# A change to a kernel

A Trainium2 kernel in raw Bass. Each change is traced through the code before it is run; then its result is given, and at the end why.

## The inputs

From the reference program:

~~~python
D_MODEL = 1024
BATCH = 1
SEQ = 512
DEPTH = 1
HEAD_DIM = 64
BRANCH_W = D_MODEL // 4
N_BRANCH = 4
N_HEADS = BRANCH_W // HEAD_DIM
SC_K = 3
SB_BLOCK = 128
SSM_GROUPS = 2
SSM_STATE = 64
SSM_CONV_K = 4
SSM_CHUNK = 256
SSM_CONV_DIM = BRANCH_W + 2 * SSM_GROUPS * SSM_STATE
MOBA_BLOCK = 256
MOBA_TOPK = 3
MOBA_QCHUNK = 128
SEQ_MULTIPLE = 256
FFN_HIDDEN = ((8 * D_MODEL + 3 * 256 - 1) // (3 * 256)) * 256
RMS_EPS = 1e-6
W_A_IN = 3 * BRANCH_W
W_B_IN = 3 * BRANCH_W
W_C_IN = BRANCH_W + SSM_CONV_DIM + N_HEADS
W_D_IN = 3 * BRANCH_W
W_G_IN = N_BRANCH * D_MODEL
IN_SPLITS = [W_A_IN, W_A_IN + W_B_IN, W_A_IN + W_B_IN + W_C_IN,
             W_A_IN + W_B_IN + W_C_IN + W_D_IN]
N_IN = W_A_IN + W_B_IN + W_C_IN + W_D_IN + W_G_IN
CHUNK = 64
EPS = 1e-6
ATT_HEADS = 16
ATT_KV_HEADS = 2
ATT_GROUP = ATT_HEADS // ATT_KV_HEADS
ATT_WIDTH = ATT_HEADS * HEAD_DIM
KV_WIDTH = ATT_KV_HEADS * HEAD_DIM
WINDOW = 128
WINDOW_CHUNKS = WINDOW // CHUNK
ROPE_THETA = 500000.0
def setup_inputs(seed=0):
    out = dict(first_inputs(seed))
    for name, value in second_inputs(seed + 1).items():
        if name != "x":
            out[name + "_2"] = value
    return out
def setup_inputs(seed=0):
    import zlib
    import numpy as np
    out = dict(_drawn_inputs(seed))
    spreads = {}
    factors = {'ssm_conv_b': 4.486,
     'ssm_norm_g': 6.155,
     'norm2_g': 4.616,
     'final_g': 2.75,
     'norm_g_2': 3.039,
     'b_merge_2': 24.563,
     'att_sinks_2': 64.0,
     'sg_b_2': 2.889,
     'sg_ln_g_2': 8.0,
     'sg_ln_b_2': 28.96}
    for name, (base, spread) in spreads.items():
        noise = np.random.default_rng([zlib.crc32(name.encode()), seed]).standard_normal(out[name].shape)
        drawn = base * np.exp(spread * noise) if base else spread * noise
        out[name] = __import__('jax').numpy.asarray(drawn.astype(out[name].dtype))
    for name, factor in factors.items():
        out[name] = (out[name] * factor).astype(out[name].dtype)
    return out
~~~

## The kernel

This version passes the check below. Parts that the changes do not touch are left out, as marked.

~~~python
import numpy as np
import concourse.bass as bass
from concourse import mybir
from contextlib import ExitStack
from dataclasses import dataclass
SEQ, DM = 512, 1024
P = 128
KD = DM // P
TT = SEQ // P
HEADS, DH = 4, 64
BW = HEADS * DH
FFN = 2816
# ... lines 13 to 17 left out
HALF = SEQ // 2
# ... lines 19 to 55 left out
def build_program(nc, x, par, cst1, cst2a, w_in, w_branch, w_o, w_gu, w_down, w_in2, sg_w, sg_b, ln_g,
# ... lines 57 to 62 left out
    with ctx:
# ... lines 64 to 67 left out
        def sem(name):
            if name not in sems:
                sems[name] = ctx.enter_context(nc.semaphore(name))
            return sems[name]
# ... lines 72 to 78 left out
        hh = place("hh", [P, KD, SEQ], 76, f32r)
        hl = place("hl", [P, KD, SEQ], 92, f32r)
# ... lines 81 to 83 left out
        sml = place("sml", [P, 256], 113)
        R = place("R", [P, SEQ], 114)
        Z0 = 116.0
        xtm = place("xtm", [P, TT, DM], Z0)
# ... lines 88 to 117 left out
        sqjunk = place("sqjunk", [P, DM], T0)
# ... lines 119 to 137 left out
        t_sum = [place(f"t_sum{i}", [P, 4, HALF], at) for i, at in enumerate((48, 52, 56, Z0 + 32))]
        t_lo = [place(f"t_lo{i}", [P, 4, HALF], at, f32r) for i, at in enumerate((48, 52, 56, Z0 + 32))]
# ... lines 140 to 148 left out
        lng = place("lng", [P, DM], Z0 + 68)
        lnb = place("lnb", [P, DM], Z0 + 72)
# ... lines 151 to 154 left out
        vg = place("vg", [P, TT, DM], Z0 + 32)
# ... lines 156 to 171 left out
        y2h, y2l = hh, hl
# ... lines 173 to 185 left out
        o_sum = [place(f"o_sum{i}", [P, 4, HALF], Z0 + at) for i, at in enumerate((80, 96, 64))]
        o_lo = [place(f"o_lo{i}", [P, 4, HALF], Z0 + at, f32r) for i, at in enumerate((80, 96, 64))]
        blk_v = [place(f"blk_v{i}", [P, 4, 512], Z0 + 32 + 8 * i) for i in range(2)]
        blk_v_lo = [place(f"blk_v_lo{i}", [P, 4, 512], Z0 + 32 + 8 * i, f32r) for i in range(2)]
        blk_a = [place(f"blk_a{i}", [P, 2, 512], Z0 + at) for i, at in enumerate((92, 100))]
        blk_a_lo = [place(f"blk_a_lo{i}", [P, 2, 512], Z0 + at, f32r) for i, at in enumerate((92, 100))]
# ... lines 192 to 195 left out
        blk_b = [place(f"blk_b{i}", [P, 2, 512], Z0 + at) for i, at in enumerate((64, 68, 90, 94))]
        q_hi = place("q_hi", [P, 4, 512], Z0, f32r)
        x_hi = [place(f"x_hi{i}", [P, 4, 512], Z0 + at, f32r) for i, at in enumerate((84, 72))]
        xr = [place(f"xr{t}", [P, DM], Z0 + 16 + 4 * t) for t in range(4)]
        fg2b = place("fg2b", [P, DM], Z0 + 68)
        sq_junk = place("sq_junk", [P, 512], Z0 + 104)
# ... lines 202 to 212 left out
        ss = sml[:, 0:4]
        rcol = sml[:, 4:8]
        dtv = sml[:, 8:24]
        dta = sml[:, 24:40]
        dts = sml[:, 40:56]
        dts2 = sml[:, 56:72]
        dtq = sml[:, 72:88]
        adt = sml[:, 88:104]
        adt_past = sml[:, 40:52]
        acs = sml[:, 104:120]
        ealog = sml[:, 120:124]
        fgng = sml[:, 124:132]
        mmx = sml[:, 132:136]
        mnm = sml[:, 136:140]
        mls = sml[:, 140:144]
        mrl = sml[:, 144:148]
        wnm = sml[:, 148:156]
        wls = sml[:, 156:164]
        wsum = sml[:, 72:88]
        wmx = sml[:, 8:72].rearrange("p (m h e i) -> p m h e i", m=8, h=2, e=2)
        ln_sum = sml[:, 172:176]
        ln_neg = sml[:, 176:180]
        ln_sq = sml[:, 180:184]
# ... lines 236 to 241 stand in the diff
        M = [mix01[:, 0:512], mix01[:, 512:1024]] + [ctx.enter_context(nc.psum_tensor(f"mix{i}", [P, 512], f32)) for i in (2, 3)]
        SQ0, SQ1, SQ2 = M[0:2], M[0:2], M[2:4]
        TURN = (M[0], M[1], M[2], M[3], G[1], G[2], G[3], M[0])
        STEPS = KD * TT
        W_AT = ((12,), (4, 20), (12,), (4, 20))
        W_END = STEPS + 5
        w_score = mix01[:, :].rearrange("p (h e c) -> p h e c", h=2, e=2)
        def w_min(v):
            return wnm[:, 4 * (v % 2):4 * (v % 2) + 4].rearrange("p (h e) -> p h e", h=2)
        def w_sums(v):
            return wsum[:, 8 * (v % 2):8 * (v % 2) + 8].rearrange("p (h e i) -> p h e i", h=2, e=2)
        def w_total(v):
            return wls[:, 4 * (v % 2):4 * (v % 2) + 4].rearrange("p (h e) -> p h e", h=2)
        def w_from(s):
            return P if s % TT == 0 else 0
# ... lines 257 to 264 left out
        def head_rows(h):
            return slice(64 * (h % 2), 64 * (h % 2) + 64)
# ... lines 267 to 298 left out
        T_END = tiles_before(N_UNITS)
        SEVEN = []
# ... lines 301 to 308 left out
        HIDDEN = [group("hidden", n0 + (0 if f else 2), part - (0 if f else 2)) for f, (n0, part, h0) in enumerate(ffn_units)]
# ... lines 310 to 365 left out
        L_P1, L_P5, L_P2, L_P3, L_P7, L_P6, L_P4 = range(7)
        R2, R3 = n_o2 % 2, (n_o2 + 1) % 2
        whole = lambda t: [t[:, 0:2, :], t[:, 2:4, :]]
        BLOCK = {L_P1: whole(blk_v[0]), L_P5: [a[:, :, :] for a in blk_a], L_P2: whole(wide(raw, R3)), L_P3: whole(wide(raw, R2)),
                 L_P7: whole(blk_v[1]), L_P6: whole(blk_q), L_P4: whole(blk_w[R3])}
        LOW = {L_P1: whole(blk_v_lo[0]), L_P5: [a[:, :, :] for a in blk_a_lo], L_P2: whole(blk_r_lo[R3]), L_P3: whole(blk_r_lo[R2]),
               L_P7: whole(blk_v_lo[1]), L_P6: whole(blk_q_lo), L_P4: whole(wide(wlo, R3))}
        HIGH = {L_P1: x_hi[0], L_P5: wide(whi, R2), L_P2: wide(wlo, R2), L_P3: wide(whi, R3), L_P7: x_hi[1], L_P6: q_hi, L_P4: x_hi[0]}
        HIGH_AT = {i: 5 * len(SEVEN) + 1 + n for n, i in enumerate((L_P1, L_P7, L_P5, L_P2, L_P3, L_P4, L_P6))}
        LOW_AT = {L_P1: ("s3_lo", len(SEVEN) + 1), L_P7: ("s3_lo", len(SEVEN) + 2), L_P2: ("s3_lo", len(SEVEN) + 3), L_P4: ("s3_lo", len(SEVEN) + 4),
                  L_P5: ("s_lo", 3 * len(SEVEN) + 1), L_P3: ("s_lo", 3 * len(SEVEN) + 2), L_P6: ("s_lo", 3 * len(SEVEN) + 3)}
        B1, B2 = M[0:2], M[2:4]
        B3, B4 = [[bank_of(T_END + 2 * i + t) for t in range(2)] for i in range(2)]
        TURN_BANK = B4 + B1
        TURNS = ((2, 0), (2, 1), (0, 0), (0, 1), (1, 0), (1, 1), (3, 0), (3, 1))
        N_SEVEN = len(SEVEN)
        C_END = SEVEN[-1].c0 + sums_of(SEVEN[-1].kind)
        p1_s, p5_s = (lambda t: blk_v[0][:, t, :]), (lambda t: blk_v[0][:, 2 + t, :])
        def kept(m):
            return slice(0, HALF if m < 4 else SEQ)
        K_GROUPS = (slice(0, 2), slice(2, 4))
        def later(ks):
            return slice(4 + ks.start, 4 + ks.stop)
# ... lines 389 to 394 left out
        def _(sp):
# ... lines 396 to 398 left out
            def load(n, src, dst=None):
                sp.dma_start(raw[:, n % 2] if dst is None else dst, src).then_inc(sem(f"raw_in{n % 2}"), 16)
# ... lines 401 to 416 left out
            for n, c in enumerate(a_cols):
                if n >= 1:
                    slot_free(n)
                    if c is None:
                        for i, cv in enumerate((IN_VD, IN_VB)):
# ... lines 422 to 433 left out
            def stream(n0, count, sources):
                with sp.Fori(0, count // 2) as i:
                    for j in range(2):
# ... lines 437 to 441 left out
                        for src, dst in parts:
                            sp.dma_start(dst, src).then_inc(sem(f"raw_in{slot}"), 16)
            def tiles_of(w, c0, k0=0, k=KD, dst=raw, at=0):
                return lambda u, slot: (cols(w, u * UC + c0, UC, k0, k), dst[:, slot, at:at + k])
# ... lines 446 to 451 left out
            for q, br in enumerate(ORDER[:2]):
                for u in range(4):
                    n = n_b0 + 4 * q + u
                    slot_free(n)
                    load(n, cols(w_in, IN_G + br * DM + u * UC, UC))
# ... lines 457 to 465 left out
            for q, br in enumerate(ORDER[2:], 2):
                stream(n_b0 + 4 * q, 4, both(tiles_of(w_in, IN_G + br * DM), tiles_of(w_branch[br], 0, 0, 2, raw_b)))
            stream(n_c0, 4, both(tiles_of(w_o, 0)))
            sp.wait_ge(sem("tile_done"), tiles_before(n_c0))
            for f, (n0, part, h0) in enumerate(ffn_units):
# ... lines 471 to 475 left out
                if f < len(FFN_PARTS) - 1:
# ... lines 477 to 480 left out
                    for i, (k0, side) in enumerate(((0, 0), (0, 1), (4, 1), (4, 0))):
# ... lines 482 to 500 left out
            def stream_pairs(n0, first, second):
                with sp.Fori(0, 4) as p:
                    for j, (w, c0) in enumerate((first, second)):
# ... lines 504 to 513 left out
            for p in range(4):
                for j, c0 in enumerate((I2_Q, I2_ZA)):
# ... lines 516 to 557 left out
            for t, h, done, count in ((2, 0, "out_dve", 1), (2, 1, "out_act", 1), (3, 0, "out_dve", 2), (3, 1, "out_act", 2),
                                      (0, 0, "row_pre", 15), (0, 1, "out_dve", 3), (1, 0, "out_act", 3), (1, 1, "out_dve", 4)):
                sp.wait_ge(sem(done), count)
                sp.dma_start(out[t * P:(t + 1) * P, h * 512:(h + 1) * 512], xr[t][:, h * 512:(h + 1) * 512]).then_inc(sem("o_out"), 16)
            sp.wait_ge(sem("o_out"), 256)
        @block.gpsimd
        def _(pool):
# ... lines 565 to 616 left out
            def seven_group(units, after):
# ... lines 618 to 624 left out
                for u, nx in zip(units, units[1:] + [None]):
                    third_rest(u)
                    if nx:
                        if u.i:
                            pool.wait_ge(sem("c_sum"), u.c0)
# ... lines 630 to 638 left out
            for f, (n0, part, h0) in enumerate(ffn_units):
# ... lines 640 to 646 left out
            def block_rest(i):
                pool.wait_ge(sem("s_hi"), HIGH_AT[i])
                for k in range(4):
                    h, c = k // 2, k % 2
                    last = nc.gpsimd.tensor_tensor(LOW[i][h][:, c, :], BLOCK[i][h][:, c, :], as_f32(HIGH[i][:, k, :]), sub)
# ... lines 652 to 661 left out
            def add_rows(t, h, kept_product, op):
                o = xr[t][:, h * 512:(h + 1) * 512]
# ... lines 664 to 677 left out
            block_rest(L_P4)
            pool.wait_ge(sem("c2_in"), 80)
            for t, h, count in ((1, 0, 2), (0, 0, 2), (2, 1, 4), (3, 1, 6)):
                pool.wait_ge(sem("row_sq"), count)
                o = xr[t][:, h * 512:(h + 1) * 512]
                tt(o, o, fg2b[:, h * 512:(h + 1) * 512], mult).then_inc(sem("row_pre"), 1)
            pool.wait_ge(sem("R2"), 4)
            pool.wait_ge(sem("row_pre"), 12)
            o = xr[0][:, 0:512]
            tt(o, o, rcol[:, 0:1].broadcast_to((P, 512)), mult).then_inc(sem("row_pre"), 1)
# ... lines 688 to 692 left out
        for h in range(HEADS):
            for slots, st in (((25 + 2 * h, 26 + 2 * h, 27 + 2 * h), "mo"), ((34 + 3 * h, 36 + 3 * h, 37 + 3 * h), "st")):
                for i, at in enumerate(slots):
# ... lines 696 to 705 left out
        def _(pe):
            mm = nc.tensor.matmul
            def gemm_fm(T, n, s, xh, xl, kts, col, first, whi_=whi, wlo_=wlo, hooks=None, ready=None):
# ... lines 709 to 716 left out
                for k in range(kts):
# ... lines 718 to 720 left out
                    mm(bank[:, :], w, xh[:, k, :], start=(k == 0), stop=False)
                    mm(bank[:, :], w, xl[:, k, :], start=False, stop=False)
# ... lines 723 to 726 left out
                for k in range(kts):
                    last = mm(bank[:, :], wlo_[:, s, k, col:col + P], xh[:, k, :], start=False, stop=(k == kts - 1))
# ... lines 729 to 731 left out
            def wide_unit(n, half, T0, hook):
                s = n % 2
                for t in range(TT):
                    o, tok = bank_of(T0 + t)[:, :], slice(t * P, (t + 1) * P)
# ... lines 736 to 739 left out
                    for i in range(4):
                        w = whi[:, s, 2 * i:2 * i + 2, :].rearrange("p a c -> p (a c)")
                        mm(o, hh[:, 4 * half + i, tok], w, start=(half == 0 and i == 0), stop=False)
                        mm(o, hl[:, 4 * half + i, tok], w, start=False, stop=False)
                    if t == 0:
                        pe.wait_ge(sem("lo_done"), 2 * n + 2)
                    for i in range(4):
                        w = wlo[:, s, 2 * i:2 * i + 2, :].rearrange("p a c -> p (a c)")
                        last = mm(o, hh[:, 4 * half + i, tok], w, start=False, stop=(half == 1 and i == 3))
# ... lines 749 to 753 left out
            def unit_fm(n, xh=hh, xl=hl, kts=KD, after=None, hooks=None, ready=None):
                for j in range(2):
                    gemm_fm(tiles_before(n) + j, n, n % 2, xh, xl, kts, j * P, j == 0, hooks=None if j else hooks,
# ... lines 757 to 759 left out
            def unit_last_k(n, xh, xl, kts, ready, between=None, between_at=0, hooks=None):
                last_k, s = kts - 1, n % 2
                tiles = [(bank_of(tiles_before(n) + j), j * P) for j in range(2)]
                for j, (bank, col) in enumerate(tiles):
# ... lines 764 to 766 left out
                    for k in range(last_k):
# ... lines 768 to 770 left out
                        mm(bank[:, :], w, xh[:, k, :], start=(k == 0), stop=False)
                        mm(bank[:, :], w, xl[:, k, :], start=False, stop=False)
# ... lines 773 to 775 left out
                    for k in range(last_k):
                        mm(bank[:, :], wlo[:, s, k, col:col + P], xh[:, k, :], start=False, stop=False)
                    if between and j == between_at:
                        between()
                pe.wait_ge(sem(ready[0]), ready[1] + kts)
                for bank, col in tiles:
                    w = whi[:, s, last_k, col:col + P]
                    mm(bank[:, :], w, xh[:, last_k, :], start=False, stop=False)
                    mm(bank[:, :], w, xl[:, last_k, :], start=False, stop=False)
                    mm(bank[:, :], wlo[:, s, last_k, col:col + P], xh[:, last_k, :], start=False, stop=True).then_inc(sem("tile_done"), 1)
# ... lines 786 to 792 left out
            def first_tile():
# ... lines 794 to 806 left out
                for k in range(KD):
# ... lines 808 to 814 left out
                    for i in {KD - 2: range(0, 4), KD - 1: range(4, KD - 1)}.get(k, ()):
                        mm(bank[:, :], wlo[:, 0, i, 0:P], hh[:, i, :], start=False, stop=False)
                    pe.wait_ge(sem("h_lo"), k + 1)
                    mm(bank[:, :], whi[:, 0, k, 0:P], hh[:, k, :], start=(k == 0), stop=False)
                    mm(bank[:, :], whi[:, 0, k, 0:P], hl[:, k, :], start=False, stop=False)
                mm(bank[:, :], wlo[:, 0, KD - 1, 0:P], hh[:, KD - 1, :], start=False, stop=True).then_inc(sem("tile_done"), 1)
# ... lines 821 to 903 left out
            def attend(bank, v, probs, h, done):
                for n, (a, w) in enumerate(REG):
# ... lines 906 to 913 left out
                last.then_inc(sem(done), 1)
# ... lines 915 to 948 left out
            for n in range(N_A):
                def after(j, n=n):
                    if n == 1 and j == 0:
                        pe.wait_ge(sem("c1_in"), 16)
                        pe.wait_ge(sem("x_kept"), KD - 4)
                        pe.wait_ge(sem("rcol"), 1)
                        for t in range(TT):
                            last = nc.tensor.transpose(M[0][:, t * P:(t + 1) * P], rcol[:, t:t + 1].broadcast_to((P, P)), ident)
# ... lines 957 to 960 left out
                elif n == 0:
                    first_tile()
                    gemm_fm(1, 0, 0, hh, hl, KD, P, True)
                else:
                    unit_fm(n, after=after)
            for i in range(N_B):
# ... lines 967 to 969 left out
                for j in range(2):
                    T = tiles_before(n) + 2 * j
                    gemm_fm(T, n, s, hh, hl, KD, j * P, j == 0)
# ... lines 973 to 979 left out
            def seven_products(u, x, ready):
                n, w, T = u.n, u.w, u.T
                left, right = slice(0, HALF), slice(HALF, SEQ)
                x_a12, x_s2, w_a22, w_s4 = (right, left, left, right) if u.kind == "hidden" else (left, right, right, left)
# ... lines 984 to 1003 left out
                else:
                    pe.wait_ge(sem("c_sum"), SEVEN[w - 1].c0 + 1)
# ... lines 1006 to 1015 left out
                product(bank(u, Z)[:, right], S3, 5).then_inc(sem("tile_done"), 1)
                pe.wait_ge(sem("s_lo"), 3 * w + 3)
                product(bank(u, W)[:, w_s4], S4, 2).then_inc(sem("tile_done"), 1)
            def after_seven(u):
                pe.wait_ge(sem("p1_read"), u.w + 1)
                pe.wait_ge(sem("c_sum"), u.c0 + 1)
            def normed(xi, k):
                if xi < 3:
                    kt, tok = ((k, slice(0, HALF)), (k + 4, slice(0, HALF)), (k + 4, slice(HALF, SEQ)))[xi]
                    return hh[:, kt, tok], hl[:, kt, tok]
                return t_hi[:, xi - 3, k, :], t_lo[xi - 3][:, k, :]
            for f, (n0, part, h0) in enumerate(ffn_units):
                if f == 0:
# ... lines 1029 to 1033 left out
                    unit_last_k(n0, hh, hl, KD, ("h_lo", KD), sum_rows)
# ... lines 1035 to 1045 left out
            unit_last_k(n_e0, hh, hl, KD, ("h_lo", 2 * KD))
# ... lines 1047 to 1060 left out
            def w_scores(v):
# ... lines 1062 to 1069 left out
                for e in range(2):
                    for i in range(2):
# ... lines 1072 to 1074 left out
                        for h in range(2):
                            r = slice(64 * h, 64 * h + 64)
# ... lines 1077 to 1112 left out
            for p in range(4):
                n = n_qz + 2 * p
                for u in range(2):
                    for j in range(2):
                        gemm_fm(tiles_before(n + u) + j, n + u, (n + u) % 2, hh, hl, KD, j * P, j == 0,
# ... lines 1118 to 1126 left out
            def normed_2(xi, k):
                if xi < 3:
                    kt, tok = ((k, slice(0, HALF)), (k + 4, slice(0, HALF)), (k + 4, slice(HALF, SEQ)))[xi]
                    return hh[:, kt, tok], hl[:, kt, tok]
                if xi == 6:
                    return hh[:, k, HALF:], hl[:, k, HALF:]
# ... lines 1133 to 1148 left out
                seven_products(u, normed_2, made if u.first else {})
                if second_of(u)[0] == "u":
                    mixing(second_of(u)[1])
            after_seven(SECOND[-1])
            pe.wait_ge(sem("sg_lo"), KD)
            for p in range(4):
                unit_fm(n_gs + 4 + p, sgh, sgl)
            def turn_input(i):
                t, h = TURNS[i]
                if i < 2:
                    pe.wait_ge(sem("tile_free"), T_END)
                elif i < 4:
                    pe.wait_ge(sem("p1_read"), N_SEVEN + i - 1)
                else:
                    pe.wait_ge(sem("o_copied"), i - 3)
# ... lines 1164 to 1173 stand in the diff
                        mm(banks[t][:, :], xl[:, k, tok], high[:, k, :], start=False, stop=False)
                    if t == 0:
                        pe.wait_ge(sem(LOW_AT[i][0]), LOW_AT[i][1])
                    for k in range(4):
                        last = mm(banks[t][:, :], xh[:, k, tok], LOW[i][k // 2][:, k % 2, :], start=False, stop=(k == 3))
# ... lines 1179 to 1184 stand in the diff
            pe.wait_ge(sem("y2_lo"), 4)
            last_product(L_P1, B1, hh[:, 0:4, left], hl[:, 0:4, left])
            turn_pair(0)()
            pe.wait_ge(sem("t_lo"), 13)
            last_product(L_P5, B2, u_hi[:, 0], o_lo[0], turn_pair(2))
            turn_pair(4)()
            pe.wait_ge(sem("y2_lo"), KD)
            last_product(L_P2, B3, hh[:, 4:8, left], hl[:, 4:8, left], turn_pair(6))
            pe.wait_ge(sem("o_copied"), 6)
            last_product(L_P3, B4, hh[:, 4:8, right], hl[:, 4:8, right])
            pe.wait_ge(sem("t_lo"), 19)
            pe.wait_ge(sem("o_copied"), 8)
            last_product(L_P7, B1, u_hi[:, 2], o_lo[2])
# ... lines 1198 to 1204 stand in the diff
            def split(n, i=0):
                if n >= N_UNITS:
                    return
                act.wait_ge(sem(f"raw_in{n % 2}"), 32 * i + raw_count(n))
                if n in FIRST_HALF:
                    act.wait_ge(sem("half_done"), FIRST_HALF.index(n) + 1)
                elif n >= 2:
                    act.wait_ge(sem("tile_done"), 4 * i + tiles_before(n - 1))
                s = n % 2
                a = lambda t: t[:, s].rearrange("p k c -> p (k c)")
                if n_b0 <= n < n_c0:
                    fn(a(whi_b), a(raw_b), ACT.Copy)
                fn(a(whi), a(raw), ACT.Copy).then_inc(sem("hi_done"), 1)
            links = [0]
            def link(ins):
                links[0] += 1
                ins.then_inc(sem("act_link"), 1)
                act.wait_ge(sem("act_link"), links[0])
            def rsqrt(dst, mean_of, n):
                link(fn(dst, mean_of, ACT.Ln, scale=1.0 / n, bias=pcol("eps", 0)))
                return fn(dst, dst, ACT.Exp, scale=-0.5)
            def sigmoid(dst, src, scale=1.0):
                return fn(dst, src, ACT.Tanh, scale=scale)
# ... lines 1228 to 1231 left out
            for m in range(KD):
# ... lines 1233 to 1237 left out
                fn(hh[:, m, :], TURN[m][:, :], ACT.Copy, scale=pcol("g1", m)).then_inc(sem("h_hi"), 1)
# ... lines 1239 to 1244 left out
            for t in range(TT):
                if t >= 1:
                    act.wait_ge(sem("ss"), t)
                fn(sqjunk[:, :], xtm[:, t, :], ACT.Square, accum_out=ss[:, t:t + 1]).then_inc(sem("ss"), 1)
            act.wait_ge(sem("ss"), TT)
            rsqrt(rcol, ss, DM).then_inc(sem("rcol"), 1)
            fn(ealog, pcol("alog", 0, 4), ACT.Exp).then_inc(sem("rcol"), 1)
            act.preload_act_table_set(EXP_TANH)
            def st_dtT():
                act.wait_ge(sem("dt_abs"), 1)
                fn(dta, dta, ACT.Exp, scale=-1.0).then_inc(sem("dt_exp"), 1)
# ... lines 1256 to 1262 left out
            def st_mh1(h):
                act.wait_ge(sem("seg"), h + 1)
                fn(dec[:, :], dec[:, :], ACT.Exp).then_inc(sem("decay"), 1)
# ... lines 1266 to 1272 left out
            def st_mo1(h):
# ... lines 1274 to 1276 left out
                for c in range(TT):
                    b, o = QBANK[c]
                    a, w = QREG[c]
                    last = fn(mp[:, a:a + w], M[b][:, o:o + w], ACT.Exp, bias=mnm[:, c:c + 1], accum_out=mls[:, c:c + 1])
# ... lines 1281 to 1290 left out
            def out_hi(bank, done, dst, name, h):
                act.wait_ge(sem(done), h + 1)
                for part, acc in halves(bank, dst[head_rows(h), h // 2, :]):
# ... lines 1294 to 1297 left out
            def st_st1(h):
# ... lines 1299 to 1308 left out
                fn(stl[:, :], stl[:, :], ACT.Exp, scale=-1.0).then_inc(sem("st_act"), 1)
                act.wait_ge(sem("st_act"), 4 * h + 2)
                fn(stl[:, :], stl[:, :], ACT.Ln, bias=1.0).then_inc(sem("st_act"), 1)
                act.preload_act_table_set(EXP_TANH)
                act.wait_ge(sem("st_vec"), 3 * h + 3)
                fn(stl[:, :], stl[:, :], ACT.Exp).then_inc(sem("st_act"), 1)
# ... lines 1315 to 1328 left out
            def st_mh2(h):
                if h % 2:
                    act.wait_ge(sem("y_mid"), h // 2 + 1)
                    fn(msqh[:, h // 2, :], sz[:, h // 2, :], ACT.Square).then_inc(sem("y_sq"), 1)
                    fn(msq[:, h // 2, :], sz[:, h // 2, :], ACT.Square).then_inc(sem("y_sq"), 1)
# ... lines 1334 to 1354 left out
            for i in range(N_B):
                n = n_b0 + i
                for j in range(2):
# ... lines 1358 to 1362 left out
                    if i // 4 == 3:
                        m = t - 24
                        act.wait_ge(sem("m_sum"), m + 1)
                        fn(mh[:, m, :], merged[:, m, :], ACT.Copy, scale=0.5).then_inc(sem("m_hi"), 1)
                    run_mix(stages, 24 + t)
            for p in range(4):
                for j in range(2):
# ... lines 1370 to 1375 left out
                    fn(hh[:, m, :], xT[:, m, :], ACT.Copy, scale=pcol("g2", m)).then_inc(sem("h_hi"), 1)
                    fn(SQ0[m % 2][:, :], xT[:, m, :], ACT.Square).then_inc(sem("sq12"), 1)
                    fn(hn[:, m, :], xT[:, m, :], ACT.Copy, scale=pcol("g2", m)).then_inc(sem("hn"), 1)
# ... lines 1379 to 1381 left out
            rsqrt(R[:, :], M[0][:, :], DM).then_inc(sem("R2"), 1)
# ... lines 1383 to 1424 left out
            def first_product(u):
                act.wait_ge(sem("part_ps"), 5 * u.w + 1)
                if u.w:
                    act.wait_ge(sem("c_sum"), SEVEN[u.w - 1].c0 + 1)
                dst = p1_t if u.kind == "hidden" else p1_u
                fn(dst[:, :], bank(u, Y)[:, 0:HALF], ACT.Copy).then_inc(sem("p1_read"), 1)
# ... lines 1431 to 1464 left out
            def gate_silu(u):
                act.wait_ge(sem("c_sum"), u.c0 + 3)
# ... lines 1467 to 1471 left out
            for f, (n0, part, h0) in enumerate(ffn_units):
# ... lines 1473 to 1494 left out
                for m in range(KD):
# ... lines 1496 to 1499 left out
                    fn(hh[:, m, :], xT[:, m, :], ACT.Copy, scale=fgng[:, m:m + 1]).then_inc(sem("h_hi"), 1)
                    if m % 2 and m < KD - 1:
                        split(n + 2)
                    fn(SQ1[m % 2][:, :], xT[:, m, :], ACT.Square)
                    fn(SQ2[m % 2][:, :], xT[:, m, :], ACT.Square, scale=pcol("fg", m)).then_inc(sem("sq12"), 1)
# ... lines 1505 to 1507 left out
            link(fn(r1[:, :], M[0][:, :], ACT.Ln, scale=1.0 / DM, bias=pcol("eps", 0)))
            fn(r2[:, :], r1[:, :], ACT.Exp, scale=-1.0).then_inc(sem("rms12"), 1)
            act.wait_ge(sem("rms12"), 1)
            fn(r1[:, :], r1[:, :], ACT.Exp, scale=-0.5).then_inc(sem("rms12"), 1)
            act.wait_ge(sem("n3_var"), 1)
            rsqrt(r2[:, :], r2[:, :], DM).then_inc(sem("rms12"), 1)
# ... lines 1514 to 1520 left out
            def w_exp(v):
                act.wait_ge(sem("w_nm"), v + 1)
                for e in range(2):
# ... lines 1524 to 1526 left out
                    for h in range(2):
                        last = fn(wp[:, s % 3, h, w_from(s):], w_score[:, h, e, w_from(s):], ACT.Exp,
                                  bias=w_min(v)[:, h, e:e + 1], accum_out=w_sums(v)[:, h, e, 0:1])
                last.then_inc(sem("w_read"), 1)
                for h in range(2):
                    last = fn(w_sums(v)[:, h, :, 1], w_min(v)[:, h, :], ACT.Exp, bias=pcol("sink", 2 * (v // 2) + h))
# ... lines 1533 to 1581 left out
            for t in range(TT):
                act.wait_ge(sem("tile_free"), tiles_before(n_vs + 4))
                fn(vg[:, t, :], vg[:, t, :], ACT.Gelu, accum_out=ln_sum[:, t:t + 1]).then_inc(sem("vs_act"), 1)
            act.wait_ge(sem("ln_var"), 1)
            for t in range(TT):
                if t:
                    act.wait_ge(sem("vs_act"), TT + t)
                fn(mix01[:, :], vg[:, t, :], ACT.Square, bias=ln_neg[:, t:t + 1], accum_out=ln_sq[:, t:t + 1]).then_inc(sem("vs_act"), 1)
# ... lines 1590 to 1602 left out
            for high, src in zip(quadrants(hh), quadrants(hn2)):
                fn(high, src, ACT.Copy).then_inc(sem("t_hi"), 1)
# ... lines 1605 to 1614 left out
            def second_act(u):
                kind, p = second_of(u)
                for j in range(2):
# ... lines 1618 to 1622 left out
                    else:
                        g = tiles2(out_of(u))[:, j, :]
                        fn(g, g, ACT.Sigmoid, bias=pcol("bm", (8 if kind == "g" else 0) + 2 * p + j)).then_inc(sem("gm_act"), 1)
# ... lines 1626 to 1637 left out
            def keep_input(i):
                t, h = TURNS[i]
                act.wait_ge(sem("o_ps"), i + 1)
                fn(xr[t][:, h * 512:(h + 1) * 512], TURN_BANK[i % 4][:, :], ACT.Copy).then_inc(sem("o_copied"), 1)
            def block_high(i):
                for h in range(2):
                    last = fn(HIGH[i][:, 2 * h:2 * h + 2, :], BLOCK[i][h], ACT.Copy)
                last.then_inc(sem("s_hi"), 1)
            def first_high(g):
                act.wait_ge(sem("t_made"), 7 + g)
                fn(u_hi[:, 0, 2 * g:2 * g + 2], o_sum[0][:, 2 * g:2 * g + 2], ACT.Copy).then_inc(sem("t_hi"), 1)
            def sum_highs(g):
                ks = K_GROUPS[g]
                act.wait_ge(sem("t_made"), 9 + g)
                fn(u_hi[:, 1, ks], o_sum[1][:, ks], ACT.Copy).then_inc(sem("t_hi"), 1)
                fn(u_hi[:, 2, ks], o_sum[2][:, ks], ACT.Copy).then_inc(sem("t_hi"), 1)
                fn(y2h[:, ks, HALF:], y2[:, ks, HALF:], ACT.Copy).then_inc(sem("t_hi"), 1)
            def keep_product(done, dst, banks, t):
                act.wait_ge(sem("last_ps"), done)
                fn(dst(t), banks[t][:, :], ACT.Copy).then_inc(sem("p1_read"), 1)
            squares = [0]
            def square_row(t, h, done):
                act.wait_ge(sem("c_sum"), C_END + done)
                if squares[0]:
# ... lines 1662 to 1667 stand in the diff
                link(fn(rcol[:, t:t + 1], row_sq[:, t, h:h + 1], ACT.Ln, scale=1.0 / DM, bias=row_b[:, t:t + 1]))
                fn(rcol[:, t:t + 1], rcol[:, t:t + 1], ACT.Exp, scale=-0.5).then_inc(sem("R2"), 1)
            def row_out(t, h, root, pre):
                act.wait_ge(sem("R2"), root)
                act.wait_ge(sem("row_pre"), pre)
                o = xr[t][:, h * 512:(h + 1) * 512]
                fn(o, o, ACT.Copy, scale=rcol[:, t:t + 1]).then_inc(sem("out_act"), 1)
            split(n_gs + 5)
            act.wait_ge(sem("wT_in"), 176)
            act.wait_ge(sem("c_sum"), C_END)
            block_high(L_P1)
            y2_high(0)
            y2_high(1)
            split(n_gs + 6)
            first_high(0)
# ... lines 1683 to 1703 left out
            act.wait_ge(sem(f"raw_in{R2}"), raw_count(n_o2))
# ... lines 1705 to 1711 left out
            keep_input(5)
            act.wait_ge(sem("wT_in"), 240)
            block_high(L_P4)
            keep_input(6)
            keep_input(7)
            block_high(L_P6)
            square_row(0, 0, 1)
            square_row(1, 0, 2)
            square_row(2, 0, 9)
            square_row(2, 1, 10)
            row_root(2, 1)
            square_row(3, 0, 12)
            square_row(3, 1, 13)
            row_root(3, 1)
            row_out(2, 1, 2, 13)
# ... lines 1727 to 1734 stand in the diff
            v = nc.vector
            tt, ts, stt = v.tensor_tensor, v.tensor_scalar, v.scalar_tensor_tensor
            links = [0]
            def link(ins):
                links[0] += 1
                ins.then_inc(sem("dve_link"), 1)
                dve.wait_ge(sem("dve_link"), links[0])
            def tile_ready(T):
                dve.wait_ge(sem("tile_done"), T + 1)
            def scaled(T, dst, scale=None):
                tile_ready(T)
                if scale is None:
                    ins = tt(dst, bank_of(T)[:, :], R[:, :], ALU.mult)
                else:
                    ins = stt(out=dst, in0=bank_of(T)[:, :], scalar=scale, in1=R[:, :], op0=ALU.mult, op1=ALU.mult)
                ins.then_inc(sem("tile_free"), 1)
                dve.wait_ge(sem("tile_free"), T + 1)
            def scaled_tm(T, dsts, w):
                tile_ready(T)
                for i, (t, dst) in enumerate(dsts):
                    last = ts(dst, G[T % 4][:, i * w:(i + 1) * w], rcol[:, t:t + 1], None, ALU.mult)
# ... lines 1756 to 1759 left out
            for m in range(KD):
                dve.wait_ge(sem("h_hi"), m + 1)
                stt(out=hl[:, m, :], in0=TURN[m][:, :], scalar=pcol("g1", m), in1=as_f32(hh[:, m, :]),
# ... lines 1763 to 1777 left out
            def conv_a(f):
                link(tt(cbuf[:, f, 2:], cbuf[:, f, 2:], xa[:, f, :], ALU.mult))
                link(ts(xa[:, f, :], cbuf[:, f, 0:SEQ], pcol("ca", f), None, ALU.mult))
                for k in (1, 2):
                    link(stt(out=xa[:, f, :], in0=cbuf[:, f, k:k + SEQ], scalar=pcol("ca", 2 * k + f), in1=xa[:, f, :],
                             op0=ALU.mult, op1=ALU.add))
                tt(xa[:, f, :], xa[:, f, :], bgate[:, f, :], ALU.mult).then_inc(sem("ya"), 1)
            def silu_out(i, dst, val):
                dve.wait_ge(sem("sig"), i + 1)
                stt(out=dst, in0=etmp[:, :], scalar=1.0, in1=val, op0=ALU.add, op1=ALU.mult).then_inc(sem("silu"), 1)
            conv_dst = [xs[:, 0, :], xs[:, 1, :], bm[:, :], cm[:, :]]
            def conv_c(f):
                d = conv_dst[f]
                link(ts(d, xbuf[:, f, 0:SEQ], half_c[:, f:f + 1], half_c[:, 16 + f:17 + f], ALU.mult, ALU.add))
                for k in (1, 2, 3):
                    last = stt(out=d, in0=xbuf[:, f, k:k + SEQ], scalar=half_c[:, 4 * k + f:4 * k + f + 1], in1=d, op0=ALU.mult, op1=ALU.add)
# ... lines 1794 to 1799 left out
            def st_dtT():
# ... lines 1801 to 1813 left out
                for d in (15, 13, 11, 9, 7, 5, 3):
                    link(stt(out=dtq, in0=dtq, scalar=1.0 / d, in1=dts2, op0=ALU.add, op1=ALU.mult))
                link(stt(out=dtq, in0=dtq, scalar=1.0, in1=dts, op0=ALU.add, op1=ALU.mult))
                link(ts(dtv, dtv, 0.0, None, ALU.max))
                link(stt(out=dtv, in0=dtq, scalar=2.0, in1=dtv, op0=ALU.mult, op1=ALU.add))
                dve.wait_ge(sem("rcol"), 2)
                stt(out=adt.rearrange("p (t h) -> p t h", h=HEADS), in0=dtv.rearrange("p (t h) -> p t h", h=HEADS), scalar=-1.0,
# ... lines 1821 to 1846 left out
            def st_mh1(h):
# ... lines 1848 to 1852 left out
                for n, (a, w) in enumerate(REG):
# ... lines 1854 to 1860 left out
            def st_mh2(h):
# ... lines 1862 to 1864 left out
                for part, acc in halves(M[0], xs[r, f, :]):
                    last = stt(out=part, in0=part, scalar=prm[r, PAR["dsk"][0] + f:PAR["dsk"][0] + f + 1], in1=acc, op0=ALU.mult, op1=ALU.add)
# ... lines 1867 to 1874 left out
            def st_mn(g):
                dve.wait_ge(sem("yrstd"), g + 1)
                stt(out=sz[:, g, :], in0=sz[:, g, :], scalar=pcol("ng", g), in1=mrs[:, g, :], op0=ALU.mult, op1=ALU.mult)\
# ... lines 1878 to 1900 left out
            def out_lo(hi_name, dst_h, dst_l, name, h):
# ... lines 1902 to 1904 left out
                for (low, acc), (high, _) in zip(halves(M[3], dst_l[r, f, :]), his):
                    last = tt(low, acc, high, ALU.subtract)
# ... lines 1907 to 1972 left out
            for i in range(N_B):
                n, br = n_b0 + i, i // 4
                for j in range(2):
# ... lines 1976 to 1981 left out
                    if br == 0:
                        stt(out=merged[:, m, :], in0=g, scalar=1.0, in1=G[(T + 1) % 4][:, :], op0=ALU.add, op1=ALU.mult)\
                            .then_inc(sem("tile_free"), 1)
                    else:
                        stt(out=g, in0=g, scalar=1.0, in1=G[(T + 1) % 4][:, :], op0=ALU.add, op1=ALU.mult)\
# ... lines 1987 to 1989 left out
                        if br == 3:
                            last.then_inc(sem("m_sum"), 1)
                            for mm_ in ([m - 1] if m else []) + ([m] if m == KD - 1 else []):
                                dve.wait_ge(sem("m_hi"), mm_ + 1)
                                stt(out=ml[:, mm_, :], in0=merged[:, mm_, :], scalar=0.5, in1=as_f32(mh[:, mm_, :]),
# ... lines 1995 to 2007 left out
            for m in range(KD):
                add_residual(tiles_before(n_c0) + m, m)
                dve.wait_ge(sem("h_hi"), KD + m + 1)
                stt(out=hl[:, m, :], in0=xT[:, m, :], scalar=pcol("g2", m), in1=as_f32(hh[:, m, :]),
# ... lines 2012 to 2032 left out
            dve.wait_ge(sem("R2"), 1)
# ... lines 2034 to 2061 left out
            def scaled_sums(u):
                dve.wait_ge(sem("tile_free"), u.T + 2)
                tt(gate_of(u), gate_of(u), R[:, :], ALU.mult).then_inc(sem("c_sum"), 1)
# ... lines 2065 to 2070 left out
            def seven_group(units, after_1, after_2, held, after_3=lambda u: None):
                if units is not HIDDEN[0]:
                    sum_rest(units[0], S2)
                for u, nx in zip(units, units[1:] + [None]):
# ... lines 2075 to 2095 left out
                    tt(pair(U2, 5 + at) if hidden else pair2(o, V2), halves_of(bank(u, X)[:, :]),
                       (p1_t if hidden else p1_u)[:, :].unsqueeze(1).broadcast_to((P, 2, HALF)), ALU.add).then_inc(sem("c_sum"), 1)
                    if nx:
                        sum_rest(nx, S2)
                    dve.wait_ge(sem("c_sum"), u.c0 + 1)
                    dve.wait_ge(sem("tile_done"), u.T + 1)
                    tt(sev[:, U3, :] if hidden else parts2[:, V3, :], bank(u, Z)[:, HALF:], sev[:, U2, :] if hidden else parts2[:, V2, :],
                       ALU.add).then_inc(sem("c_sum"), 1)
                    dve.wait_ge(sem("c_sum"), u.c0 + 2)
# ... lines 2105 to 2118 left out
            for f, (n0, part, h0) in enumerate(ffn_units):
# ... lines 2120 to 2132 left out
                if f < len(FFN_PARTS) - 1:
                    def block_sum(m):
                        dst, src = ((2, 1), (1, 0), (0, 2), (3, 0))[m]
# ... lines 2136 to 2140 left out
                        tt(blk_b[dst][:, :, :], blk_b[dst][:, :, :], blk_b[src][:, :, :], ALU.add).then_inc(sem("o2_sum"), 1)
# ... lines 2142 to 2151 left out
                def second_sums(done, first=True, second=True):
                    if first:
                        dve.wait_ge(sem("sq12"), KD + done + 1)
                        accumulate(acc1, SQ1, done, KD + 2 * done)
                    if second:
                        accumulate(acc2, SQ2, done, KD + 2 * done)
                for m in range(KD):
# ... lines 2159 to 2162 left out
                    stt(out=hl[:, m, :], in0=xT[:, m, :], scalar=fgng[:, m:m + 1], in1=as_f32(hh[:, m, :]),
# ... lines 2164 to 2182 left out
            stt(out=key_s[:, :], in0=G[T % 4][:, :], scalar=DH ** -0.5, in1=cs2[:, 1, :], op0=ALU.mult, op1=ALU.mult)\
                .then_inc(sem("key_s"), 1)
            for kv in range(2):
                for half in range(2):
                    r = slice(64 * kv, 64 * kv + 64)
                    last = stt(out=k2[64 * half:64 * half + 64, kv, :], in0=G[T % 4][r, :], scalar=DH ** -0.5, in1=cs2[r, 0, :],
# ... lines 2189 to 2193 left out
            v.tensor_copy(rcol, M[2][:, :].rearrange("p (t c) -> p t c", t=TT)[:, :, 0]).then_inc(sem("rcol_read"), 1)
# ... lines 2195 to 2238 left out
            def w_slot(between=None):
# ... lines 2240 to 2243 left out
                if between:
                    between()
# ... lines 2246 to 2253 left out
            def gate_attention(p):
                for m in (2 * p, 2 * p + 1):
                    dve.wait_ge(sem("za_e"), m + 1)
                    stt(out=za_tile(m), in0=za_e[:, m % 2, :], scalar=1.0, in1=za_tile(m), op0=ALU.add, op1=ALU.mult)\
                        .then_inc(sem("za"), 1)
                dve.wait_ge(sem("za"), 2 * p + 2)
            for p in range(4):
# ... lines 2261 to 2277 left out
                def scale_x(j):
                    m = 2 * p + j
                    stt(out=xT[:, m, :], in0=xT[:, m, :], scalar=pcol("fg", m), in1=r1[:, :], op0=ALU.mult, op1=ALU.mult)\
# ... lines 2281 to 2306 left out
            for p in range(4):
                n = n_vs + p
                for t in range(TT):
                    if p % 2:
                        T = tiles_before(n - 1) + t
                        tile_ready(T)
                        ts(vg[:, t, p // 2 * 512:p // 2 * 512 + 512], bank_of(T)[:, :], rcol[:, t:t + 1], None, ALU.mult)\
# ... lines 2314 to 2320 left out
            def layer_norm_means():
                dve.wait_ge(sem("vs_act"), TT)
                ts(ln_neg, ln_sum, -1.0 / DM, None, ALU.mult).then_inc(sem("ln_var"), 1)
            def layer_norm_roots():
                dve.wait_ge(sem("vs_act"), 2 * TT)
                link(ts(lrs, ln_sq, 1.0 / DM, EPS, ALU.mult, ALU.add))
                v.reciprocal(lrs, lrs).then_inc(sem("ln_var"), 1)
            def layer_norm_first(t):
                dve.wait_ge(sem("ln_rs"), 1)
                link(stt(out=vg[:, t, :], in0=vg[:, t, :], scalar=ln_neg[:, t:t + 1], in1=lng[:, :], op0=ALU.add, op1=ALU.mult))
            def layer_norm_second(t):
                stt(out=vg[:, t, :], in0=vg[:, t, :], scalar=lrs[:, t:t + 1], in1=lnb[:, :], op0=ALU.mult, op1=ALU.add)\
                    .then_inc(sem("vb_ready"), 1)
            def normed_input():
                for k in range(KD):
                    if k == 4:
                        layer_norm_means()
                    last = stt(out=hn2[:, k, :], in0=xT[:, k, :], scalar=pcol("ng2", k), in1=r2[:, :], op0=ALU.mult, op1=ALU.mult)
# ... lines 2339 to 2350 left out
            def split_rest(i):
                dve.wait_ge(sem("t_hi"), i + 8)
                tt(quadrants(hl)[i], quadrants(hn2)[i], as_f32(quadrants(hh)[i]), ALU.subtract).then_inc(sem("t_lo"), 1)
# ... lines 2354 to 2431 left out
            def block_rest(i):
                dve.wait_ge(sem("s_hi"), HIGH_AT[i])
                for h in range(2):
                    last = tt(LOW[i][h], BLOCK[i][h], as_f32(HIGH[i][:, 2 * h:2 * h + 2, :]), ALU.subtract)
                last.then_inc(sem("s_lo"), 1)
            def first_sum(g):
                ks = slice(2 * g, 2 * g + 2)
                dve.wait_ge(sem("y2_sum"), ks.stop)
                tt(o_sum[0][:, ks], y2[:, ks, HALF:], y2[:, ks, 0:HALF], ALU.subtract).then_inc(sem("t_made"), 1)
            def first_rest(g):
                ks = slice(2 * g, 2 * g + 2)
# ... lines 2443 to 2469 left out
            def half_of(t, h):
                return xr[t][:, h * 512:(h + 1) * 512]
            def combine(dst, a, b, op, done):
                dve.wait_ge(sem("last_ps"), done)
                tt(dst, a, b, op).then_inc(sem("c_sum"), 1)
            def first_squares(rows, count):
                dve.wait_ge(sem("row_sq"), count)
                ts(row_b[:, rows], row_sq[:, rows, 0], 1.0 / DM, EPS, ALU.mult, ALU.add).then_inc(sem("row_b"), 1)
            def row_out(t, h, root):
                dve.wait_ge(sem("R2"), root)
                o = half_of(t, h)
                stt(out=o, in0=o, scalar=rcol[:, t:t + 1], in1=fg2b[:, h * 512:(h + 1) * 512], op0=ALU.mult, op1=ALU.mult)\
                    .then_inc(sem("out_dve"), 1)
            for t in range(2):
                dve.wait_ge(sem("row_pre"), 5 + t)
                combine(half_of(t, 0), B3[t][:, :], half_of(t, 0), ALU.add, 5 + t)
            for t in range(2):
                if t:
                    dve.wait_ge(sem("row_pre"), 9)
                combine(half_of(2 + t, 0), B4[t][:, :], half_of(2 + t, 0), ALU.add, 7 + t)
            first_squares(slice(0, 2), 2)
            for t in range(2):
                if t:
                    dve.wait_ge(sem("row_pre"), 10)
                combine(half_of(2 + t, 1), half_of(2 + t, 1), B1[t][:, :], ALU.subtract, 9 + t)
                combine(half_of(t, 1), half_of(t, 1), B1[t][:, :], ALU.subtract, 9 + t)
            dve.wait_ge(sem("c_sum"), C_END + 8)
            for t in range(2):
                combine(half_of(2 + t, 0), half_of(2 + t, 0), B2[t][:, :], ALU.subtract, 11 + t)
                combine(half_of(2 + t, 1), half_of(2 + t, 1), B2[t][:, :], ALU.add, 11 + t)
                combine(half_of(t, 1), half_of(t, 1), B2[t][:, :], ALU.add, 11 + t)
                first_squares(slice(2 + t, 3 + t), 3 + 2 * t)
            dve.wait_ge(sem("c2_in"), 80)
            row_out(2, 0, 2)
# ... lines 2504 to 2510 stand in the diff
    i = np.arange(P)
    f = np.float32
    cst1 = np.concatenate([np.eye(P, dtype=f), (i[:, None] <= i[None, :]).astype(f), np.ones((P, P), f),
                           np.where(i[None, :] >= i[:, None], f(NEG), f(0)).astype(f),
                           np.where(i[None, :] > i[:, None], f(NEG), f(0)).astype(f)], 1)
    half = 8
    inv = f(500000.0) ** (-(np.arange(half, dtype=f) * f(2.0)) / f(16))
    ang = np.arange(SEQ, dtype=f)[None, :] * inv[:, None].astype(f)
    cos, sin = np.ones((64, SEQ), f), np.zeros((64, SEQ), f)
    cos[0:8] = cos[8:16] = np.cos(ang)
    sin[0:8], sin[8:16] = np.sin(ang), -np.sin(ang)
    cst2a = np.concatenate([np.tile(cos, (2, 1)), np.tile(sin, (2, 1))], 1)
    return cst1, cst2a
def kernel(x, norm1_g, w_in, conv_a_w, ssm_conv_w, ssm_conv_b, ssm_dt_bias, ssm_a_log, ssm_d, ssm_norm_g, w_branch,
           w_o, norm2_g, w_gate_up, w_down, final_g, norm_g_2, w_in_2, b_merge_2, att_sinks_2, sg_w_2, sg_b_2,
# ... lines 2526 to 2534 left out
        np.full((P, 1), EPS, np.float32)], axis=1))
# ... lines 2536 to 2547 left out
    out = nc.dram_tensor("out", (SEQ, DM), mybir.dt.float32, kind="ExternalOutput").ap()
    build_program(nc, *ins, out)
    r = run_bass_kernel_spmd(nc, [arrays], core_ids=[0])
    return np.asarray(r.results[0]["out"]).reshape(1, SEQ, DM)
~~~

## The check

Each version is built for the chip and then run in the instruction-level simulator with its race detector on. The run must end, and the outputs must be finite and agree with the reference within bounds. A version can fail by a data race, a semaphore race, a deadlock, NaN or inf, wrong values, a read of memory that it has not written, or a refusal by the build. The simulator fills memory that was never written with NaN and refuses most reads of bytes that still belong to an earlier tile.

## Change 1, to the kernel above

~~~diff
--- before.py
+++ after.py
@@ -236,6 +236,7 @@
         lrs = sml[:, 228:232]
         row_sq = sml[:, 172:180].rearrange("p (t h) -> p t h", h=2)
         row_b = sml[:, 180:184]
+        row_sq2 = sml[:, 184:186]
         half_c = sml[:, 232:252]
         G = [ctx.enter_context(nc.psum_tensor(f"gemm{i}", [P, 512], f32)) for i in range(4)]
         mix01 = ctx.enter_context(nc.psum_tensor("mix01", [P, 1024], f32))
@@ -1164,10 +1165,10 @@
                 for c in range(4):
                     last = nc.tensor.transpose(TURN_BANK[i % 4][:, c * P:(c + 1) * P], xT[:, 4 * h + c, t * P:(t + 1) * P], ident)
                 last.then_inc(sem("o_ps"), 1)
-            def last_product(i, banks, xh, xl, between=None):
+            def last_product(i, banks, xh, xl, between=None, tiles=2):
                 high = HIGH[i]
                 pe.wait_ge(sem("s_hi"), HIGH_AT[i])
-                for t in range(2):
+                for t in range(tiles):
                     tok = slice(t * P, (t + 1) * P)
                     for k in range(4):
                         mm(banks[t][:, :], xh[:, k, tok], high[:, k, :], start=(k == 0), stop=False)
@@ -1179,6 +1180,15 @@
                     last.then_inc(sem("last_ps"), 1)
                     if t == 0 and between:
                         between()
+            def last_tile(i, dst, xh, xl):
+                tok, high = slice(P, 2 * P), HIGH[i]
+                for c in (slice(0, 256), slice(256, 512)):
+                    for k in range(4):
+                        mm(dst[:, c], xh[:, k, tok], high[:, k, c], start=(k == 0), stop=False)
+                        mm(dst[:, c], xl[:, k, tok], high[:, k, c], start=False, stop=False)
+                    for k in range(4):
+                        last = mm(dst[:, c], xh[:, k, tok], LOW[i][k // 2][:, k % 2, c], start=False, stop=(k == 3))
+                    last.then_inc(sem("last_ps"), 1)
             def turn_pair(i):
                 return lambda: (turn_input(i), turn_input(i + 1))
             left, right = slice(0, HALF), slice(HALF, SEQ)
@@ -1198,7 +1208,8 @@
             pe.wait_ge(sem("p1_read"), N_SEVEN + 4)
             last_product(L_P6, B2, u_hi[:, 1], o_lo[1])
             pe.wait_ge(sem("c_sum"), C_END + 2)
-            last_product(L_P4, B3, hh[:, 0:4, right], hl[:, 0:4, right])
+            last_product(L_P4, B3, hh[:, 0:4, right], hl[:, 0:4, right], tiles=1)
+            last_tile(L_P4, B3[1], hh[:, 0:4, right], hl[:, 0:4, right])
         @block.scalar
         def _(act):
             fn = nc.scalar.activation
@@ -1662,6 +1673,11 @@
                     act.wait_ge(sem("row_sq"), squares[0])
                 squares[0] += 1
                 fn(sq_junk[:, :], xr[t][:, h * 512:(h + 1) * 512], ACT.Square, accum_out=row_sq[:, t, h:h + 1]).then_inc(sem("row_sq"), 1)
+            def square_half(n, done):
+                act.wait_ge(sem("c_sum"), C_END + done)
+                act.wait_ge(sem("row_sq"), squares[0])
+                squares[0] += 1
+                fn(sq_junk[:, 0:256], xr[1][:, 256 + 256 * n:512 + 256 * n], ACT.Square, accum_out=row_sq2[:, n - 1:n]).then_inc(sem("row_sq"), 1)
             def row_root(t, h):
                 act.wait_ge(sem("row_b"), 1 if t < 2 else t)
                 act.wait_ge(sem("row_sq"), squares[0])
@@ -1727,8 +1743,12 @@
             square_row(0, 1, 15)
             row_root(0, 1)
             row_out(3, 1, 3, 14)
-            square_row(1, 1, 16)
-            row_root(1, 1)
+            square_half(1, 16)
+            square_half(2, 17)
+            act.wait_ge(sem("row_b"), 4)
+            act.wait_ge(sem("row_sq"), squares[0])
+            link(fn(rcol[:, 1:2], row_sq2[:, 1:2], ACT.Ln, scale=1.0 / DM, bias=row_b[:, 1:2]))
+            fn(rcol[:, 1:2], rcol[:, 1:2], ACT.Exp, scale=-0.5).then_inc(sem("R2"), 1)
             row_out(1, 0, 5, 11)
         @block.vector
         def _(dve):
@@ -2504,7 +2524,11 @@
             dve.wait_ge(sem("c_sum"), C_END + 14)
             combine(half_of(0, 1), B3[0][:, :], half_of(0, 1), ALU.add, 13)
             row_out(3, 0, 3)
-            combine(half_of(1, 1), B3[1][:, :], half_of(1, 1), ALU.add, 14)
+            combine(xr[1][:, 512:768], B3[1][:, 0:256], xr[1][:, 512:768], ALU.add, 14)
+            combine(xr[1][:, 768:], B3[1][:, 256:], xr[1][:, 768:], ALU.add, 15)
+            dve.wait_ge(sem("row_sq"), 8)
+            stt(out=row_b[:, 1:2], in0=row_sq2[:, 0:1], scalar=1.0 / DM, in1=row_b[:, 1:2], op0=ALU.mult, op1=ALU.add)\
+                .then_inc(sem("row_b"), 1)
             row_out(0, 1, 4)
             row_out(1, 1, 5)
 def constants():
~~~

### Trace

1. Hunks in order.
 - Adds `row_sq2 = sml[:, 184:186]`.
 - `last_product` gains `tiles=2`, its loop bound.
 - New `last_tile`: writes one PSUM bank in column halves 0:256 and 256:512, with `last_ps` raised after each.
 - The L_P4 call becomes `tiles=1` on B3[0] plus `last_tile` on B3[1].
 - New `square_half` on the scalar engine: reads xr[1], writes `sq_junk[:, 0:256]` and `row_sq2`, raises `row_sq`.
 - `square_row(1, 1, 16)` and `row_root(1, 1)` are replaced by two half squares, a wait on `row_b` 4, Ln and Exp.
 - On the vector engine, one combine of B3[1] becomes two (`last_ps` 14 and 15), followed by a wait `row_sq` 8 and an `stt` into `row_b[:, 1:2]`.

2. Does `sml[:, 184:186]` overlap something live? The printed names run `ln_sq` 180:184, then `lrs` 228:232 and `half_c` 232:252. `wls` ends at 164 and `row_b` is 180:184. No printed view covers 184 or 185. Each column is written by `accum_out=row_sq2[:, n - 1:n]`: n=1 writes column 0, n=2 writes column 1. The vector engine reads column 0 and the scalar engine column 1, both after those writes if the counts hold.

3. `last_ps` counts. L_P1 gives 2, L_P5 4, L_P2 6, L_P3 8, L_P7 10, L_P6 12. L_P4 with tiles=1 gives 13, and the halves give 14 and 15. The combines wait 13 for B3[0], 14 for columns 0:256 and 15 for 256:512. Each threshold names the matching producer.

4. `c_sum` counts after C_END. The first two loops make 4, the next makes 8, and the last loop adds 6 for 14. `half_of(0, 1)` is 15, and the two new combines are 16 and 17. `square_half(1, 16)` reads xr[1] columns 512:768 and `square_half(2, 17)` reads 768:1024. Both ranges agree with the combine that wrote them.

5. `row_sq` counts. Before the halves: (0,0) 1, (1,0) 2, (2,0) 3, (2,1) 4, (3,0) 5, (3,1) 6, (0,1) 7. The first half waits 7 and makes 8; the second waits 8 and makes 9, so the shared `sq_junk` is ordered. The Ln waits 9. The vector engine's `row_sq` 8 is reached only through the first half, so it may read column 0.

6. `row_b` counts. `first_squares(slice(0, 2), 2)` makes 1, and the calls for rows 2 and 3 make 2 and 3. The new `stt` makes 4, awaited by the scalar engine before Ln. Is its in-place read of `row_b[:, 1:2]` ordered after its own engine's first write? `row_root(3, 1)` waits `row_b` 3 on the scalar engine, which later raises `row_sq` to 8. The vector engine waits for that, so the chain is complete. `row_root(0, 1)` reads column 0 only, apart from this write.

7. Arithmetic: `row_b` becomes row_sq2[0]/DM plus the earlier first half and EPS. The Ln adds row_sq2[1]/DM. The sum covers all 1024 columns once. R2 reaches 5 after this Exp, as `row_out(1, 1, 5)` and `row_out(1, 0, 5, 11)` expect.

8. Could the new vector wait close a cycle? It stands ahead of `row_out(0, 1, 4)`. The scalar engine reaches the first half after `row_out(3, 1, 3, 14)`. Pool supplies `row_pre` 14 from its four-row loop, which needs `row_sq` 6 at most. The next pool step needs R2 4, from `row_root(0, 1)`, which precedes the half squares. The tensor engine needs nothing later than `c_sum` C_END + 2. None of these printed waits depends on the delayed `row_out`.

9. Operands of `last_tile`. `high` is x_hi[0], [P, 4, 512], and `high[:, k, c]` is [P, 256]. LOW is indexed by half, then k % 2, then c. `tok = slice(P, 2 * P)` is the old t=1. The `s_hi` and LOW_AT waits were performed in the tiles=1 call on the same queue. All shapes fit.

10. Does the second half's start flag damage the first? `start=(k == 0)` fires again at c = 256:512 in the same 2 KiB bank. The Trainium skill's PSUM page says first_mm clears the bits over the whole bank in the written quadrants but leaves the data. Columns 0:256 have already received their last accumulation, and no later matmul adds to them. Values survive.

11. Who touches bank B3[1] while the second half runs? The first pass ends in `last.then_inc(sem("last_ps"), 1)`, making 14. The loop has no wait before the next `mm(dst[:, c], ...)`, so the tensor engine starts twelve matmuls into columns 256:512 at once. At 14, the vector engine is free to run `combine(xr[1][:, 512:768], B3[1][:, 0:256], ..., 14)`, which reads the same [P, 512] fp32 tensor. That tensor is 2048 bytes, exactly one bank, on all four quadrants.

12. Do disjoint columns excuse it? The PSUM page says a TensorE write and a VectorE read of one bank and quadrant together raise `PSUM_COLLISION`, even at disjoint columns, and tells authors to guard by bank × quadrant. The only semaphore between the engines is 14, which orders the read after half 0 and says nothing about half 1. In the old code 14 came after the last write of B3[1], so the read stood alone.

13. Can timing keep them apart? The vector engine may be late with `row_out(3, 0, 3)`, but nothing enforces that. Once half 0 finishes, twelve 256-column matmuls remain, a long window. B3[0], read at 13 while the tensor engine writes B3[1], is a different bank and closes.

14. Weighing: counts, values and the in-place update hold. The one open place is the unordered pair on bank B3[1], a tensor-engine write of columns 256:512 against the vector read of 0:256. The forecast is a PSUM bank conflict reported as a data race. The doubt is whether the detector works by bank or by byte, since by bytes the two accesses are disjoint.

Verdict before the run: it fails with a data race (chance of passing: 30 in 100).

### Result

The version failed with a data race.

~~~text
PsumBankConflict: PSUM bank conflict (core 0): DVE READ(gemm3) and the earlier PE WRITE(gemm3) both use PSUM bank 3, partitions 0-31, and nothing orders them: the earlier instruction is PE instruction #7287 and engine DVE is only synchronized with PE instructions through #7275.
Prior Instruction I-10136 :  PE Matmult out=[dt.float32@gemm3_set+256:[[512, 128], [1, 256]]] in=[dt.float32r@wlo_51_set+1792:[[4096, 128], [1, 256]], dt.float32r@hh_56_set+1920:[[4096, 128], [1, 128]]] start_tensor_calc=False stop_tensor_calc=True tile_size=(128, 128) tile_position=(0, 0)  update:S[last_ps]++1
Current Instruction I-14751 : DVE TensorTensor wait:S[last_ps]>=14 out=[dt.float32@xr1_192_set+512:[[1024, 128], [1, 256]]] in=[dt.float32@gemm3_set:[[512, 128], [1, 256]], dt.float32@xr1_192_set+512:[[1024, 128], [1, 256]]] op=AluOpType.add  update:S[c_sum]++1
~~~

## Trying a fix

Steps 11 and 12 found this fault. The message's gemm3 is B3[1]: its DVE TensorTensor waiting for last_ps 14 reads columns 0:256, while the PE Matmult writes at +256, LOW pass of the second half. That half needs another bank, freed first.

~~~diff
--- before.py
+++ after.py
@@ -1181,7 +1181,9 @@
                     if t == 0 and between:
                         between()
-            def last_tile(i, dst, xh, xl):
+            def last_tile(i, dsts, xh, xl):
                 tok, high = slice(P, 2 * P), HIGH[i]
-                for c in (slice(0, 256), slice(256, 512)):
+                for dst, c in zip(dsts, (slice(0, 256), slice(256, 512))):
+                    if c.start:
+                        pe.wait_ge(sem("c_sum"), C_END + 4)
                     for k in range(4):
                         mm(dst[:, c], xh[:, k, tok], high[:, k, c], start=(k == 0), stop=False)
@@ -1210,5 +1212,5 @@
             pe.wait_ge(sem("c_sum"), C_END + 2)
             last_product(L_P4, B3, hh[:, 0:4, right], hl[:, 0:4, right], tiles=1)
-            last_tile(L_P4, B3[1], hh[:, 0:4, right], hl[:, 0:4, right])
+            last_tile(L_P4, (B3[1], B4[1]), hh[:, 0:4, right], hl[:, 0:4, right])
         @block.scalar
         def _(act):
@@ -2526,5 +2528,5 @@
             row_out(3, 0, 3)
             combine(xr[1][:, 512:768], B3[1][:, 0:256], xr[1][:, 512:768], ALU.add, 14)
-            combine(xr[1][:, 768:], B3[1][:, 256:], xr[1][:, 768:], ALU.add, 15)
+            combine(xr[1][:, 768:], B4[1][:, 256:], xr[1][:, 768:], ALU.add, 15)
             dve.wait_ge(sem("row_sq"), 8)
             stt(out=row_b[:, 1:2], in0=row_sq2[:, 0:1], scalar=1.0 / DM, in1=row_b[:, 1:2], op0=ALU.mult, op1=ALU.add)\
~~~

The read at 14 and the second half's writes now use different banks. B4[1] held L_P3, whose printed combine raises c_sum to C_END + 4; the new wait covers it. That combine needs last_ps 8 and row_pre 9, so a cycle is unlikely. The risks are a left-out reader of B4[1] and a fault hidden behind the first in the half-square chain; the printed counts there hold. Chance of passing: 88 in 100.

The patched version passed the check.

The run confirms that the two halves no longer conflict and that the half-square chain behind them passes; the patched version was not run on a chip. The patch cures the fault: the early read at 14 and both half squares stay. The second half now waits for `c_sum` at `C_END + 4`, which reusing `B4[1]` needs. `B4[0]`, whose combine raises `C_END + 3`, looks usable too, but no run tried it. The fix's sentence that the half needs another bank was too strict: a wait for `c_sum` at `C_END + 16` before the second half would also order the two accesses in `B3[1]` (not run).

## Why change 1 failed

PSUM accesses of two engines have to be ordered by bank and quadrant, so disjoint columns do not help. The checker's message and the Trainium skill's PSUM page both state this. Before the change, `last_ps` 14 followed the last write of `B3[1]`, so the read stood alone. A chip would be at risk too: that page reports `PSUM_COLLISION`, and mostly wrong data for the reader, when two such streams overlap in time (not run).

The trace in hindsight. Steps 11 and 12 decided it. Step 2 rested partly on left-out lines, since only printed views of `sml` could be compared. The closing doubt, bank or byte, is settled: the checker goes by bank and partitions, not by the columns touched. The patched version keeps the `row_sq2`, `row_sq` 8 and `row_b` 4 changes, so the check reports no failure from those either.

To carry over. When a matmul tile is split into column halves so that another engine can read the first half early, check whether both halves share a PSUM bank. If they do, either the early semaphore follows the bank's last write, or the second half waits until the early read is done, or the second half goes to another bank whose earlier reader has been waited for.
